# A change to a kernel

A Trainium2 kernel in raw Bass. Each change is traced through the code before it is run; then its result is given, and at the end why.

## The inputs

From the reference program:

~~~python
D_MODEL = 1024
BATCH = 1
SEQ = 512
DEPTH = 2
N_MEM = 256
D_MIX = D_MODEL
D_RWKV = D_MIX // 2
RW_HEAD = 64
RW_HEADS = D_RWKV // RW_HEAD
RW_W_RANK = 64
RW_A_RANK = 64
RW_G_RANK = 128
RW_V_RANK = 32
RW_SPLITS = [D_RWKV, 2 * D_RWKV, 3 * D_RWKV, 3 * D_RWKV + RW_W_RANK, 3 * D_RWKV + RW_W_RANK + RW_A_RANK]
RW_COLS = 3 * D_RWKV + RW_W_RANK + RW_A_RANK + RW_G_RANK
D_S5 = D_MIX - D_RWKV
S5_CH = 16
S5_GROUPS = D_S5 // S5_CH
S5_STATE = 64
D_IN = RW_COLS + D_S5
XA_HEADS = 4
XA_HEAD = D_MODEL // XA_HEADS
PEER_HEADS = 8
PEER_NKEYS = 128
PEER_N = PEER_NKEYS * PEER_NKEYS
PEER_DQ = 256
PEER_DHALF = PEER_DQ // 2
PEER_TOPK = 16
PEER_BLOCK = 128
RMS_EPS = 1e-6
GN_EPS = 64e-5
kernel_name = 'hybrid_rwkv7_s5_peer_memxattn'
~~~

The reference program's inputs, by name, type and shape:

~~~text
x: float32 [1, 512, 1024]
mem: float32 [1, 256, 1024]
norm_mix: float32 [2, 1024]
w_in: float32 [2, 1024, 2304]
rw_mu: float32 [2, 1792]
rw_w0: float32 [2, 512]
rw_w2: float32 [2, 64, 512]
rw_a0: float32 [2, 512]
rw_a2: float32 [2, 64, 512]
rw_g2: float32 [2, 128, 512]
rw_kk: float32 [2, 512]
rw_ka: float32 [2, 512]
rw_rk: float32 [2, 8, 64]
rw_v0: float32 [1, 512]
rw_v1: float32 [1, 1024, 32]
rw_v2: float32 [1, 32, 512]
rw_lnx_g: float32 [2, 512]
rw_lnx_b: float32 [2, 512]
s5_a_re: float32 [2, 32, 64]
s5_a_im: float32 [2, 32, 64]
s5_log_dt: float32 [2, 32]
s5_b_re: float32 [2, 32, 64, 16]
s5_b_im: float32 [2, 32, 64, 16]
s5_c_re: float32 [2, 32, 16, 64]
s5_c_im: float32 [2, 32, 16, 64]
s5_d: float32 [2, 512]
s5_glu_w: float32 [2, 512, 512]
s5_glu_b: float32 [2, 512]
s5_out_g: float32 [2, 512]
w_out: float32 [2, 1024, 1024]
norm_xa: float32 [2, 1024]
norm_mem: float32 [2, 1024]
xa_wq: float32 [2, 1024, 1024]
xa_wk: float32 [2, 1024, 1024]
xa_wv: float32 [2, 1024, 1024]
xa_wo: float32 [2, 1024, 1024]
norm_ffn: float32 [2, 1024]
peer_wq: float32 [2, 1024, 2048]
peer_keys: float32 [2, 8, 2, 128, 128]
peer_u: float32 [2, 16384, 1024]
peer_v: float32 [2, 16384, 1024]
norm_final: float32 [1024]
~~~

## The kernel

This version passes the check below. Parts that the changes do not touch are left out, as marked.

~~~python
import math
from contextlib import ExitStack
import concourse.bass as bass
from concourse import mybir
F32 = mybir.dt.float32
BF16 = mybir.dt.bfloat16
F32R = mybir.dt.float32r
ALU = mybir.AluOpType
ACT = mybir.ActivationFunctionType
AX = mybir.AxisListType
P = 128
D = 1024
KD = D // P
T = 512
DEPTH = 2
N_MEM = 256
D_HALF = 512
KH = D_HALF // P
RW_TILES = 14
IN_TILES = 18
HEADS, HEAD = 8, 64
CH = 64
NCH = T // CH
TB = T // P
S5_PAIRS = 16
S5_C = 16
SC = 8
SN = T // SC
XA_HEADS, XA_HEAD = 4, 256
PH, NKEY, TOPK = 8, 128, 16
HALF_KEYS = NKEY // 2
RMS_EPS, GN_EPS = 1e-6, 64e-5
# ... lines 33 to 47 left out
        self.sem, self.base, self.n = sem, 0, 0
    def at(self, n):
        return self.base + n
# ... lines 51 to 54 left out
        self.nc, self.ctx, self.dram, self.known = nc, ctx, dram, {}
        self.c, self.made = {}, 0
        self.xT = self.vec = self.vectors = None
# ... lines 58 to 73 left out
    def link(ins):
        s.n += 1
        ins.then_inc(s.sem, 1)
        engine.wait_ge(s.sem, s.n)
# ... lines 78 to 91 left out
        link(pool.affine_select(out=wide[:, k, :], in_=hm, compare_op=ALU.is_gt if strict else ALU.is_ge,
                                fill=0.0, base=0, pattern=[[1, P]], channel_multiplier=-1))
        both(c["gram_mask"][:, k, :], wide[:, k, :])
    link(pool.affine_select(out=wide[:, 0, :], in_=hm, compare_op=ALU.is_gt, fill=0.0, base=0,
                            pattern=[[-1, P]], channel_multiplier=1))
# ... lines 97 to 104 left out
        link(pool.affine_select(out=o[:, :, 1, :], in_=o[:, :, 1, :], compare_op=ALU.is_ge, fill=0.0,
                                base=0, pattern=[[-2 * b, P // (2 * b)], [0, b]], channel_multiplier=1))
        link(pool.affine_select(out=o[:, :, 1, :], in_=o[:, :, 1, :], compare_op=ALU.is_gt, fill=0.0,
                                base=b, pattern=[[2 * b, P // (2 * b)], [0, b]], channel_multiplier=-1))
# ... lines 109 to 113 left out
    link(pool.affine_select(out=ev, in_=ev, compare_op=ALU.not_equal, fill=1.0, base=-1,
                            pattern=[[-2, P // 2], [0, 1]], channel_multiplier=1))
# ... lines 116 to 118 left out
    squared, summed, meaned, rooted = (pg.counts(f"norm_{n}") for n in ("squared", "summed", "meaned", "rooted"))
# ... lines 120 to 124 left out
        root, rstd = (ctx.enter_context(pg.sbuf(n, [P, T], F32)) for n in ("final_root", "final_rstd"))
        ps = [ctx.enter_context(pg.psum(f"final_ps{b}", [P, T // 2], F32)) for b in range(2)]
        halves = [slice(h * T // 2, (h + 1) * T // 2) for h in range(2)]
# ... lines 128 to 179 left out
    at = VEC[name] + k
# ... lines 181 to 192 left out
        self.high, self.low = (pg.placed(f"{name}_x_{n}", [P, KD, T], F32R, at) for n, at in (("high", high), ("low", low)))
# ... lines 194 to 198 left out
def vec(pg, name):
    n = {"mu": RW_TILES}.get(name, KD if name.startswith("norm") else KH)
    return pg.vec[:, VEC[name]:VEC[name] + n]
def mixer(pg, layer):
    nc, dram = pg.nc, pg.dram
    def buf(own, name, shape):
        return own.enter_context(pg.sbuf(name, shape, F32))
    with ExitStack() as whole:
        mixT = buf(whole, "mixT", [P, KD, T])
        with ExitStack() as rw:
# ... lines 209 to 212 left out
            with ExitStack() as inner:
# ... lines 214 to 219 left out
                e_in = [m[n][:, :, :].rearrange("p t n -> p (t n)").rearrange("p (g a n) -> p g a n", g=4, a=2)
                        for n in ("kk", "lw", "cum", "v")]
                taps = m["ar"][:, :, :, :, :].rearrange("p t b a n -> p (t b a n)").rearrange("p (t k n) -> p t k n", t=4, n=P)
                u_by_step = m["rk"][:, 1].rearrange("p t n -> p (t n)").rearrange("p (t g n) -> p t g n", t=KH, g=4)
# ... lines 224 to 226 left out
                s_sum = buf(inner, "s5_sum", [P, 4, 4, 2, SN])
            rounded = {n: rw.enter_context(pg.sbuf(f"{n}_rounded", sh, F32R)) for n, sh in shared.items()}
            buf(rw, "states_kept", [P, 2, NCH, KH, HEAD])
            rounded["sum"] = rw.enter_context(pg.sbuf("sum_rounded", [P, KH, T], F32R))
            st["both"] = states
# ... lines 232 to 238 stand in the diff
    lw, cum, e, av, kk = (m[n] for n in ("lw", "cum", "e", "av", "kk"))
    rT, kT, gate, uT = rk[:, 0], rk[:, 1], mixT[:, 0:KH, :], mixT[:, KH:KD, :]
    p_end = m["p_end"]
    squared, summed, meaned, rooted = (pg.counts(f"norm_{n}") for n in ("squared", "summed", "meaned", "rooted"))
# ... lines 243 to 248 left out
    small_loaded, squashed, cleared = pg.counts("lora_loaded"), pg.counts("lora_squashed"), pg.counts("cleared")
    low, low_taken = pg.counts("lora_summed"), pg.counts("lora_taken")
    v1_summed, v1_taken, v2_summed, v2_taken = (pg.counts(n) for n in ("v1_summed", "v1_taken", "v2_summed", "v2_taken"))
    first_loaded, first_stored = pg.counts("v_first_loaded"), pg.counts("v_first_stored")
    kk_made, kk_squared, kk_summed, kk_rooted = (pg.counts(n) for n in ("kk_made", "heads_squared", "heads_summed", "heads_rooted"))
    kk_turned, kk_widened, kk_spread, kk_scaled = pg.counts("turned"), pg.counts("heads_widened"), pg.counts("spread"), pg.counts("kk_scaled")
# ... lines 255 to 257 left out
             [wag[:, i, :] for i in range(2)]
# ... lines 259 to 265 stand in the diff
        buf("in_x_room", [P, KD, T])
        raw = [buf(f"in_w{b}", [P, D]) for b in range(IN_RAW)]
        wh, wl = ([buf(f"in_w_{n}{b}", [P, D], F32R) for b in range(IN_SPLIT)] for n in ("high", "low"))
        raw_of = lambda j: first["raw"][j] if j < 2 else raw[j % IN_RAW]
# ... lines 270 to 285 stand in the diff
            def load(j):
# ... lines 287 to 291 left out
            sp.dma_start(wa[0:64], dram["w2"][layer]).then_inc(small_loaded.sem, 16)
            sp.dma_start(wa[64:128], dram["a2"][layer]).then_inc(small_loaded.sem, 16)
# ... lines 294 to 300 stand in the diff
                    sp.dma_start(dram["xa_k"][1][:, k0:k1, :], pg.k_out[:, k0:k1, :]).then_inc(k_stored.sem, 16)
                for l in range(DEPTH):
                    own = slice(l * S5_PAIRS, (l + 1) * S5_PAIRS)
# ... lines 304 to 310 left out
            if layer == 0:
# ... lines 312 to 314 left out
                sp.wait_ge(k_stored.sem, k_stored.at(16 * len(K_PARTS)))
# ... lines 316 to 321 stand in the diff
        @block.tensor
        def _(pe):
            def tile(j):
# ... lines 325 to 327 left out
                for n, k in enumerate(PLANE_ORDER):
# ... lines 329 to 333 left out
                    w = slice(k * P, (k + 1) * P)
# ... lines 335 to 352 stand in the diff
                    pe.wait_ge(small_loaded.sem, small_loaded.at(16 * small))
                if j in LORA_AFTER:
# ... lines 355 to 379 stand in the diff
                        if t >= 2:
                            pe.wait_ge(v2_taken.sem, v2_taken.at(t - 1))
                        pe.matmul(ps[(4, 7)[t % 2]][:, :], v2[:, t * P:(t + 1) * P], vl[:, :], start=True, stop=True) \
# ... lines 383 to 390 left out
        def _(act):
            def high(j):
# ... lines 393 to 395 left out
                    act.wait_ge(loaded[j % IN_RAW].sem, loaded[j % IN_RAW].at(16 * ((j - 2) // IN_RAW + 1)))
# ... lines 397 to 417 stand in the diff
                act.wait_ge(squares_added.sem, squares_added.at(n - 2))
# ... lines 419 to 421 left out
            act.activation(root, rstd, ACT.Sqrt).then_inc(rooted.sem, 1)
            for j in range(IN_TILES):
                if j + IN_SPLIT < IN_TILES:
                    high(j + IN_SPLIT)
                if j == 2:
                    act.wait_ge(shifted.sem, shifted.at(2))
                    act.activation(wag[:, 1, :], wag[:, 1, :], ACT.Sigmoid)
                    act.activation(wag[0:64, 0, :], wag[0:64, 0, :], ACT.Tanh).then_inc(squashed.sem, 1)
                if j in LORA_AFTER:
                    take_lora(j - 3, LORA_AFTER[j])
                if j in (5, 6):
                    for t in (2 * (j - 5), 2 * (j - 5) + 1):
                        act.wait_ge(kk_made.sem, kk_made.at(t + 1))
                        act.activation(kk_sq[:, t, :], kk[:, t, :], ACT.Square).then_inc(kk_squared.sem, 1)
                if j == 7:
                    act.wait_ge(logs_made.sem, logs_made.at(1))
                    act.activation(lw[:, :, :], lw[:, :, :], ACT.Exp, scale=DECAY_SCALE).then_inc(exps_made.sem, 1)
# ... lines 439 to 449 stand in the diff
                    act.wait_ge(b_made.sem, b_made.at(1))
                    for t in (0, 1) if j == 12 else (2, 3):
                        act.wait_ge(v2_summed.sem, v2_summed.at(t + 1))
                        act.activation(av[:, t, :], ps[(4, 7)[t % 2]][:, :], ACT.Sigmoid, bias=vec(pg, "v0")[:, t:t + 1]) \
                            .then_inc(v2_taken.sem, 1)
        @block.vector
        def _(dve):
# ... lines 457 to 508 left out
            dve.tensor_scalar(rstd, ps[7][:, :], 1.0 / D, RMS_EPS, ALU.mult, ALU.add).then_inc(meaned.sem, 1)
            if layer:
                dve.wait_ge(small_loaded.sem, small_loaded.at(16 * small))
                dve.tensor_tensor(v1[:, :, :], v1[:, :, :], gain.rearrange("p (k a) -> p k a", a=1).to_broadcast([P, KD, 32]), ALU.mult) \
                    .then_inc(v1_scaled.sem, 1)
            dve.wait_ge(rooted.sem, rooted.at(1))
            link(dve.reciprocal(rstd, root))
            dve.wait_ge(cleared.sem, cleared.at(1))
            for j in range(IN_TILES):
# ... lines 518 to 522 left out
                if 2 <= j < 6:
                    t = j - 2
# ... lines 525 to 531 stand in the diff
                        last = dve.tensor_tensor_scan(cum[:, t, :], pg.c["chunk_keep"][:, :], lw[:, t, :], 0.0, ALU.mult, ALU.add)
# ... lines 533 to 539 stand in the diff
                    dve.wait_ge(low_taken.sem, low_taken.at(12))
                    for t in range(KH):
                        last = dve.tensor_scalar(ka[:, t, :], av[:, t, :], -1.0, vec(pg, "ka")[:, t:t + 1], ALU.add, ALU.mult)
                    link(last)
# ... lines 544 to 551 stand in the diff
                    receive((2, 3))
                if j == 10:
                    for t in range(KH):
                        dve.wait_ge(kk_spread.sem, kk_spread.at(t + 1))
                        last = dve.tensor_tensor(kk[:, t, :], kk[:, t, :], wide[t][:, :], ALU.mult)
# ... lines 557 to 586 left out
                if j == 16:
                    dve.wait_ge(rk_summed.sem, rk_summed.at(1))
                    for t in range(KH):
                        last = dve.tensor_tensor(e[:, t, :], wide[t][:, :], v[:, t, :], ALU.mult)
                    link(last)
# ... lines 592 to 598 stand in the diff
    for s, n in ((v1_summed, 1), (v1_taken, 1), (v2_summed, KH), (v2_taken, KH), (first_loaded, 16)) if layer else \
# ... lines 600 to 618 left out
def rwkv_chunks(pg, layer, r, st, ps, e_in, first_taps, uT, u_by_step):
# ... lines 620 to 624 left out
    taps_loaded = pg.counts("s5_taps_loaded")
    with ExitStack() as ctx:
        def buf(name, shape):
            return [ctx.enter_context(pg.sbuf(f"{name}{s}", shape, F32)) for s in range(SEATS)]
        tok = buf("tok", [P, 2, 5, P])
        gram = buf("gram", [P, 4, 4, CH])
        low, inner = (buf(n, [P, 4, CH]) for n in ("low", "inner"))
# ... lines 632 to 634 left out
        halves = [(h, slice(64 * h, 64 * h + 64)) for h in range(2)]
# ... lines 636 to 803 left out
                        dve.tensor_tensor(st["rq"][:, p, tb * P:(tb + 1) * P].rearrange("p (c n) -> p c n", c=2), ends[:, :, q, 1, :],
                                          r["ar"][:, p, tb, 1, :].rearrange("p (c n) -> p c n", c=2), ALU.add)
# ... lines 806 to 852 left out
HALF_TILES = [("glu", i) for i in range(4)] + [("first", i) for i in range(7)] + [("second", i) for i in range(7)] + \
# ... lines 854 to 856 left out
MAP_PIECES = [(part, k0) for part in (1, 0) for k0 in (0, SC // 2)]
def mixer_tail(pg, layer, m, st, banks, e_in, u_by_step, s_sum, taps, rounded, mixT):
    nc, dram = pg.nc, pg.dram
    y, rq, hh, bonus = st["y"], st["rq"], st["hh"], m["e"]
# ... lines 861 to 867 left out
    squared, var_summed, varied, rooted = (pg.counts(n) for n in ("heads_squared", "heads_summed", "gn_varied", "heads_rooted"))
    turned, widened, spread, spread_taken = (pg.counts(n) for n in ("turned", "heads_widened", "spread", "gn_spread_taken"))
    in_loaded = [pg.counts(f"s5_in_loaded{t}") for t in range(4)]
    s_in, s_taken = pg.counts("s5_in_summed"), pg.counts("s5_in_taken")
    turns_loaded, taps_loaded = pg.counts("s5_loaded"), pg.counts("s5_taps_loaded")
    map_loaded, map_made = [pg.counts(f"s5_map_loaded{b}") for b in range(2)], pg.counts("s5_map_made")
    x_made, y_in, skipped, cleared = (pg.counts(n) for n in ("s5_states_made", "s5_y_summed", "s5_skipped", "cleared"))
# ... lines 875 to 884 left out
    with ExitStack() as ctx:
        def buf(name, shape, dt=F32):
# ... lines 887 to 898 stand in the diff
        both = rounded["ar"][:, :, :, :, :].rearrange("p t b a n -> p (t b a n)").rearrange("p (a t n) -> p a t n", a=2, n=T)
# ... lines 900 to 913 stand in the diff
        @block.sync
        def _(sp):
            def load(j):
                kind, i = HALF_TILES[j]
# ... lines 918 to 922 left out
            sp.wait_ge(taps_loaded.sem, taps_loaded.at(16))
            sp.dma_start(taps[:, 2:4], dram["s5_taps"][layer][:, 2:4]).then_inc(taps_loaded.sem, 16)
            sp.dma_start(taps[:, 0], dram["s5_taps"][layer][:, 0]).then_inc(taps_loaded.sem, 16)
            sp.dma_start(turns[:, :, :, :], dram["s5_turns"][layer]).then_inc(turns_loaded.sem, 16)
            for n in range(len(MAP_PIECES)):
                part, k0 = MAP_PIECES[n]
                if n >= 2:
                    sp.wait_ge(map_made.sem, map_made.at(n - 1))
                sp.dma_start(packed[n % 2][:, :, :, :], dram["s5_g"][layer][:, part, k0:k0 + SC // 2]).then_inc(map_loaded[n % 2].sem, 16)
# ... lines 932 to 934 left out
            for j in range(NHALF, len(HALF_TILES)):
                load(j)
                if j == 13:
                    sp.wait_ge(out_summed.sem, out_summed.at(1))
# ... lines 939 to 944 stand in the diff
            def taps_of(some):
                for j in some:
                    t, k = j // SC, j % SC
                    pe.matmul(yps[t][:, k:SC, :], taps[:, t, k, :], u8[:, t, 0:SC - k, :],
                              start=(k == 0), stop=False, skip_group_check=True)
            def half_tile(j, k0=0, k1=KH):
                kind, i = HALF_TILES[j]
# ... lines 952 to 965 left out
            halves = [(h, slice(64 * h, 64 * h + 64)) for h in range(2)]
            def s5_in(some):
                for j in some:
                    t, g, part = j // 8, j // 2 % 4, j % 2
                    if g == part == 0:
# ... lines 971 to 978 stand in the diff
                if n >= 2:
                    pe.wait_ge(stepped.sem, stepped.at(n - 1))
                for p in range(KH):
                    for h, hs in halves:
                        last = pe.matmul(step_ps[hs, p, :], st["f"][hs, n, p, :], hh[hs, n - 1, p, :], start=True, stop=True)
# ... lines 984 to 987 left out
            pe.wait_ge(taps_loaded.sem, taps_loaded.at(48))
            taps_of(range(2 * SC, 3 * SC))
            for t in range(KH):
                pe.wait_ge(s_taken.sem, s_taken.at(t + 1))
                for n in range(1, NCH):
                    for h, hs in halves:
                        last = pe.matmul(at_front[t][hs, n * CH:(n + 1) * CH], hh[hs, n - 1, t, :],
                                         rq[hs, t, n * CH:(n + 1) * CH], start=True, stop=True)
                last.then_inc(y_summed.sem, 1)
            taps_of(range(3 * SC, 3 * SC + 4))
            for t in range(KH):
                pe.wait_ge(y_added.sem, y_added.at(t + 1))
# ... lines 1000 to 1013 stand in the diff
                        q, rows = 4 * t + g, slice(32 * g, 32 * g + 32)
                        last = pe.matmul(yps[t][rows, k, :], out_map[part][:, k, q, :], x[:, part, q, 0:SN],
# ... lines 1016 to 1031 stand in the diff
            for t in range(KH):
                s5_out(t, 1).then_inc(y_in.sem, 1)
# ... lines 1034 to 1040 left out
            for j in range(4, 8):
                pe.wait_ge(skipped.sem, skipped.at(j - 3))
# ... lines 1043 to 1052 left out
        def _(act):
# ... lines 1054 to 1067 left out
            def widen(n):
                part, k0 = MAP_PIECES[n]
                act.wait_ge(map_loaded[n % 2].sem, map_loaded[n % 2].at(16 * (n // 2 + 1)))
                for h in range(2):
# ... lines 1072 to 1077 stand in the diff
            for g in range(4):
                act.activation(s_sum[:, :, g].rearrange("p t a n -> p t (a n)"), in_ps[g][:, :].rearrange("p (t n) -> p t n", n=P),
                               ACT.Copy).then_inc(s_taken.sem, 1)
# ... lines 1081 to 1085 left out
            for t in range(KH):
# ... lines 1087 to 1097 stand in the diff
                act.wait_ge(glu_high.sem, glu_high.at(2 * t + 1))
                split_high(act, rhs["glu"][0][:, t, :], yT[:, t, :]).then_inc(glu_high.sem, 1)
            for i in range(KH):
# ... lines 1101 to 1104 left out
                act.activation(glu[:, i, :], place["glu"][i][:, :], ACT.Sigmoid, bias=vec(pg, "glu_b")[:, i:i + 1]).then_inc(gated.sem, 1)
# ... lines 1106 to 1112 left out
            act.activation(rstd[:, :], rstd[:, :], ACT.Sqrt).then_inc(out_rooted.sem, 1)
# ... lines 1114 to 1124 left out
        def _(dve):
            link = linker(dve, vec_step)
            def low(j):
# ... lines 1128 to 1133 left out
            def turn(j):
                q = slice(8 * (j % 2), 8 * (j % 2) + 8)
                pairs = s_sum[:, :, :, :, :].rearrange("p t g a n -> p (t g) a n")[:, q]
                out, part, by = ((tmp[:, 0], 0, rotr), (tmp[:, 1], 1, roti), (sc[:, 0], 0, roti), (sc[:, 1], 1, rotr))[j // 2]
# ... lines 1138 to 1141 left out
            dve.wait_ge(turns_loaded.sem, turns_loaded.at(16))
# ... lines 1143 to 1145 left out
            for t in range(KH):
                dve.wait_ge(y_summed.sem, y_summed.at(t + 1))
                dve.tensor_tensor(y[:, t, CH:T], y[:, t, CH:T], at_front[t][:, CH:T], ALU.add).then_inc(y_added.sem, 1)
# ... lines 1149 to 1159 left out
            scan = lambda part: dve.tensor_tensor_scan(pairs(sc[:, part]), pairs(keep), pairs(rot[:, part]), 0.0, ALU.mult, ALU.add)
            scan(0)
# ... lines 1162 to 1171 stand in the diff
            dve.tensor_tensor(x[:, 1, :, 1:SN + 1], rot[:, 0], rot[:, 1], ALU.add).then_inc(x_made.sem, 1)
            for t in range(KH):
                dve.wait_ge(spread.sem, spread.at(t + 1))
                last = dve.scalar_tensor_tensor(out=y[:, t, :], in0=y[:, t, :], scalar=vec(pg, "lnx_g")[:, t:t + 1],
# ... lines 1176 to 1179 left out
            for t in range(KH):
                dve.wait_ge(y_in.sem, y_in.at(t + 1))
                dve.scalar_tensor_tensor(out=yT[:, t, :], in0=uT[:, t, :], scalar=vec(pg, "s5_d")[:, t:t + 1], in1=ps[4 + t][:, :],
                                         op0=ALU.mult, op1=ALU.add).then_inc(skipped.sem, 1)
# ... lines 1184 to 1221 left out
            def take(j):
                i = HALF_TILES[j][1]
                dve.wait_ge(summed.sem, summed.at(j + 1))
                dve.tensor_tensor(pg.xT[:, i, :], pg.xT[:, i, :], place["second"][i][:, :], ALU.add).then_inc(taken.sem, 1)
# ... lines 1226 to 1244 left out
            take(seconds[7])
# ... lines 1246 to 1252 stand in the diff
        s.passed(n)
    for j in range(len(HALF_TILES)):
        loaded[j % NHALF].passed(16)
SMALL = 24
RING = 4
KGROUPS = {"b": ((0, 4), (4, 8)), "c": ((0, 3), (3, 6), (6, 9))}
PROLOGUE_TILES = [(x, l, i) for x, l in (("k", 0), ("v", 0), ("v", 1), ("k", 1)) for i in range(KD)]
# ... lines 1260 to 1263 left out
def prologue(pg):
    nc, c, dram = pg.nc, pg.c, pg.dram
    LQ = DEPTH * S5_PAIRS
    basics_made, made, cleared, taps_cleared = (pg.counts(n) for n in ("basics_made", "constants_made", "cleared", "taps_cleared"))
    pool_step, vec_step = pg.counts("pool_step"), pg.counts("vec_step")
    vec_loaded, small_loaded, raw_loaded = pg.counts("vectors_loaded"), pg.counts("s5_small_loaded"), pg.counts("s5_loaded")
# ... lines 1270 to 1272 left out
    squared, summed, meaned, rooted = (pg.counts(f"norm_{n}") for n in ("squared", "summed", "meaned", "rooted"))
# ... lines 1274 to 1287 left out
    with ExitStack() as ctx:
        def buf(name, shape):
            return ctx.enter_context(pg.sbuf(name, shape, F32))
# ... lines 1291 to 1295 left out
        root, rstd = buf("mem_root", [P, N_MEM]), buf("mem_rstd", [P, N_MEM])
# ... lines 1297 to 1299 left out
        small = buf("s5_small", [P, SMALL, LQ])
# ... lines 1301 to 1306 left out
        both = buf("s5_both", [P, 2, 4, S5_PAIRS, 16])
# ... lines 1308 to 1325 left out
            sp.dma_start(pg.vectors[:, :, :], dram["vec"].rearrange("l p n -> p l n")).then_inc(vec_loaded.sem, 16)
# ... lines 1327 to 1362 left out
                    sp.dma_start(pg.xT[:, k:k + 2, :], dram["xT"][:, k:k + 2, :]).then_inc(x_loaded.sem, 16)
# ... lines 1364 to 1727 left out
            split_low(dve, ahead_tile["low"][:, :], ahead_tile["raw"][0][:, :], ahead_tile["high"][:, :]).then_inc(low_made.sem, 1)
# ... lines 1729 to 1746 left out
XA_RING, XA_OWN = 3, 4
XA_UNITS = [(hd, tb) for hd in range(XA_HEADS) for tb in range(TB)]
def cross_attention(pg, layer):
    nc, dram = pg.nc, pg.dram
# ... lines 1751 to 1758 left out
    squared, squares_summed, meaned, rooted = (pg.counts(f"norm_{n}") for n in ("squared", "summed", "meaned", "rooted"))
# ... lines 1760 to 1764 left out
        def buf(name, shape, offset, dt=F32):
            return pg.placed(name, shape, dt, offset)
        v, kT, qT = buf("xa_v", [P, 2, D], 41376), buf("xa_k", [P, KD, N_MEM], 49568), buf("xa_q", [P, KD, T], 57760)
        ahead, after = pg.to_xa, pg.to_peer
# ... lines 1769 to 1772 left out
        probT, rstd, root = buf("xa_probT", [P, 2, 2, T], 90528), buf("xa_rstd", [P, T], 188960), buf("xa_root", [P, T], 191008)
        prob, stats = buf("xa_prob", [P, 2, N_MEM], 193056), buf("xa_stats", [P, 3, units], 195104)
        ps = [ctx.enter_context(pg.psum(f"xa_ps{b}", [P, T], F32)) for b in range(8)]
# ... lines 1776 to 2023 left out
RAWQ = 4
# ... lines 2025 to 2042 left out
DOWN = list(range(NKEY - KEPT, NKEY)) + list(range(NKEY - KEPT))
# ... lines 2044 to 2058 left out
STREAM = stream_order()
UPS = len(STREAM)
# ... lines 2061 to 2077 left out
    onehots_made, spread, gates_taken = pg.counts("onehots_made"), pg.counts("spread"), pg.counts("gates_taken")
# ... lines 2079 to 2083 left out
    squared, meaned, rooted, squares_summed = (pg.counts(f"norm_{n}") for n in ("squared", "meaned", "rooted", "summed"))
# ... lines 2085 to 2087 left out
    after, follows = pg.to_front, layer + 1 < DEPTH
# ... lines 2089 to 2096 left out
        def buf(name, shape, dt=F32, own=ctx):
            return own.enter_context(pg.sbuf(name, shape, dt))
# ... lines 2099 to 2109 left out
        row = [buf(f"row{b}", [P, D]) for b in range(NROW)]
# ... lines 2111 to 2141 left out
        ps = [ctx.enter_context(pg.psum(f"peer_ps{b}", [P, T], F32)) for b in range(KD)]
# ... lines 2143 to 2315 left out
                pe.matmul(ps[k][:, TD:T], own_sum[:, k * P:(k + 1) * P], pg.c["ident"][:, :], start=True, stop=True).then_inc(own_turned.sem, 1)
# ... lines 2317 to 2662 left out
                split_low(dve, ahead_tile["low"][:, :], ahead_tile["raw"][0][:, :], ahead_tile["high"][:, :]).then_inc(low_made.sem, 1)
# ... lines 2664 to 2697 left out
def build(nc, dram, out):
    with ExitStack() as ctx:
        def keep(name, shape, dt=F32):
            return ctx.enter_context(nc.sbuf_tensor(name, shape, dt))
        pg = Program(nc, ctx, dram)
        pg.xT = keep("xT", [P, KD, T])
        pg.vectors = keep("vec", [P, DEPTH, NVEC])
# ... lines 2705 to 2708 left out
        pg.to_front = Ahead(pg, "front", 212960, 143904, (115232, 117280), 113184)
        for high, low, raw1, of in ((45472, 61856, 57760, 0), (45472, 49568, 53664, 1)):
            pg.front_tile.append({"raw": [pg.placed(f"front_tile{of}_w{b}", [P, D], F32, at) for b, at in ((0, 41376), (1, raw1))],
                                  "high": pg.placed(f"front_tile{of}_high", [P, D], F32R, high),
                                  "low": pg.placed(f"front_tile{of}_low", [P, D], F32R, low)})
        pg.rot, pg.keep = pg.placed("s5_rot", [P, 2, DEPTH * S5_PAIRS, SN], F32, 70176), pg.placed("s5_keep", [P, DEPTH * S5_PAIRS, SN], F32, 86560)
        pg.k_out = pg.placed("mem_sq", [P, KD, N_MEM], F32, 49568)
        prologue(pg)
        pg.to_xa = Ahead(pg, "xa", 207648, 143904, (224032,), 226080)
        pg.to_peer = Ahead(pg, "peer", 212960, 196576, (147680,), 145632)
        pg.xa_tile = [pg.placed(f"xa_first_{n}", [P, D], dt, at)
                      for n, dt, at in (("w", F32, 176672), ("high", F32R, 168480), ("low", F32R, 172576))]
        pg.peer_tiles = [pg.placed(f"peer_tile{b}", [P, D], F32, 74144 + b * 4096) for b in range(NRAW)]
        pg.peer_split = [pg.placed(f"peer_tile_{n}", [P, D], F32R, at) for n, at in (("high", 86432), ("low", 98720))]
        for layer in range(DEPTH):
# ... lines 2724 to 2776 left out
    dram, sent = {}, {}
# ... lines 2778 to 2780 left out
        dram[name] = nc.dram_tensor(f"in_{name}", v.shape, mybir.dt.from_np(v.dtype), kind="ExternalInput").ap()
# ... lines 2782 to 2786 left out
        dram[name] = nc.dram_tensor(name, shape, F32, kind="Internal").ap()
# ... lines 2788 to 2791 left out
~~~

## The check

Each version is built for the chip and then run in the instruction-level simulator with its race detector on. The run must end, and the outputs must be finite and agree with the reference within bounds. A version can fail by a data race, a semaphore race, a deadlock, NaN or inf, wrong values, a read of memory that it has not written, or a refusal by the build. The simulator fills memory that was never written with NaN and refuses most reads of bytes that still belong to an earlier tile.

## Change 1, to the kernel above

~~~diff
--- before.py
+++ after.py
@@ -232,7 +232,14 @@
             mixer_tail(pg, layer, m, st, banks, e_in, u_by_step, s_sum, taps, rounded, mixT)
 IN_ORDER = (12, 13, 4, 5, 6, 7, 0, 1, 2, 3, 8, 9, 10, 11, 14, 15, 16, 17)
 IN_RAW, IN_SPLIT, IN_ZB = 3, 3, 3
-LORA_AFTER = {3: "w", 4: "a", 5: "g"}
+LORA_AFTER = {3: (("w", 0), ("a", 0), ("w", 1), ("a", 1)), 4: (("w", 2), ("a", 2), ("w", 3), ("a", 3)),
+              5: tuple(("g", t) for t in range(4))}
+def head_rows(act, pg, out):
+    for tb in range(TB):
+        rows = slice(32 * tb, 32 * tb + 32)
+        own = pg.c["ident"][rows, 32 * tb:32 * tb + 2 * KH].rearrange("p (h a) -> p h a", a=1)
+        last = act.activation(out[rows, :].rearrange("p (h n) -> p h n", n=HEAD), own.to_broadcast([32, 2 * KH, HEAD]), ACT.Copy)
+    return last
 def front(pg, layer, m):
     nc, dram = pg.nc, pg.dram
     mixT, v, rk, wag, ar = m["mixT"], m["v"], m["rk"], m["wag"], m["ar"]
@@ -259,7 +266,7 @@
     gain, mu = vec(pg, "norm_mix"), vec(pg, "mu")
     ahead, first, ready = pg.to_front, pg.front_tile[layer], READY[layer]
     place = lambda j: (2, 3, 0, 1)[j] if j < 4 else j % 2
-    small = 3 + 2 * (layer > 0)
+    small = 3 + 5 * (layer > 0)
     with ExitStack() as ctx:
         def buf(name, shape, dt=F32):
             return ctx.enter_context(pg.sbuf(name, shape, dt))
@@ -270,16 +277,17 @@
         high_of = lambda j: wh[j % IN_SPLIT] if j else first["high"]
         low_of = lambda j: wl[j % IN_SPLIT] if j else first["low"]
         zb = [buf(f"zb{b}", [P, T + 1]) for b in range(IN_ZB)]
-        turned = buf("kk_root", [P, TB, 2 * KH])
+        turned, pick = buf("kk_root", [P, P]), buf("kk_pick", [P, 62])
         root, rstd = v[:, 0, :], buf("in_rstd", [P, T])[:, :]
         scratch = ar[:, :, :, :, :].rearrange("p t b a n -> p (t b a n)").rearrange("p (x t n) -> p x t n", x=2, n=T)
         kk_sq, ka = scratch[:, 0], scratch[:, 1]
         wa, g2 = scratch[:, 1, 0, :], scratch[:, 1, 1, :]
         if layer:
-            v1, v2, vl = buf("v1", [P, KD, 32]), buf("v2", [32, T]), buf("vl", [32, T])
+            v1, v2, vl = buf("v1", [P, KD, 32]), buf("v2", [P, T]), buf("vl", [P, T])
         ps = [ctx.enter_context(pg.psum(f"front_ps{b}", [P, T], F32)) for b in range(8)]
         wide = [ps[b] for b in (2, 3, 5, 6)]
-        sums = ps[4][:, 0:TB * 2 * KH].rearrange("p (b h) -> p b h", b=TB)
+        lora_ps = wide
+        sums = ps[4][:, 0:P]
         block = ctx.enter_context(nc.Block())
         @block.sync
         def _(sp):
@@ -294,7 +302,8 @@
             sp.dma_start(g2, dram["g2"][layer]).then_inc(small_loaded.sem, 16)
             if layer:
                 sp.dma_start(v1[:, :, :], dram["v1"][layer - 1]).then_inc(small_loaded.sem, 16)
-                sp.dma_start(v2[:, :], dram["v2"][layer - 1]).then_inc(small_loaded.sem, 16)
+                for c in range(4):
+                    sp.dma_start(v2[32 * c:32 * c + 32, :], dram["v2"][layer - 1]).then_inc(small_loaded.sem, 16)
             load(4)
             if layer == 0:
                 for k0, k1 in K_PARTS:
@@ -316,6 +325,7 @@
                 sp.wait_ge(turns_stored.sem, turns_stored.at(32 * DEPTH))
         @block.gpsimd
         def _(pool):
+            pool.memset(pick[:, :], 0.0)
             for b in range(IN_ZB):
                 last = pool.memset(zb[b][:, 0:1], 0.0)
             last.then_inc(cleared.sem, 1)
@@ -335,18 +345,18 @@
                     last = product(pe, ps[place(j)][:, :], (high_of(j)[:, w], low_of(j)[:, w]), (ahead.high[:, k, :], ahead.low[:, k, :]),
                                    n == 0, n == KD - 1)
                 last.then_inc(in_summed.sem, 1)
-            def lora(n, kind):
+            def lora(n, some):
                 pe.wait_ge(squashed.sem, squashed.at(1))
                 if n == 0:
                     pe.wait_ge(in_taken.sem, in_taken.at(2))
-                for t in range(KH):
-                    x = 4 * n + t
-                    if x >= 2:
-                        pe.wait_ge(low_taken.sem, low_taken.at(x - 1))
+                for i, (kind, t) in enumerate(some):
+                    x = 4 * n + i
+                    if x >= 4:
+                        pe.wait_ge(low_taken.sem, low_taken.at(x - 3))
                     cols = slice(t * P, (t + 1) * P)
                     lhs, rhs = {"w": (wa[0:64, cols], wag[0:64, 0, :]), "a": (wa[64:128, cols], wag[64:128, 0, :]),
                                 "g": (g2[:, cols], wag[:, 1, :])}[kind]
-                    pe.matmul(ps[2 + x % 2][:, :], lhs, rhs, start=True, stop=True).then_inc(low.sem, 1)
+                    pe.matmul(lora_ps[x % 4][:, :], lhs, rhs, start=True, stop=True).then_inc(low.sem, 1)
             for j in range(IN_TILES):
                 tile(j)
                 if j == 2:
@@ -355,25 +365,29 @@
                     if j == 5 and layer:
                         pe.wait_ge(v1_scaled.sem, v1_scaled.at(1))
                         for k in range(KD):
-                            last = pe.matmul(ps[7][0:32, :], v1[:, k, :], pg.xT[:, k, :], start=(k == 0), stop=(k == KD - 1))
+                            last = pe.matmul(ps[7][32 * (k % 4):32 * (k % 4) + 32, :], v1[:, k, :], pg.xT[:, k, :],
+                                             start=(k < 4), stop=(k >= 4))
                         last.then_inc(v1_summed.sem, 1)
                         pe.wait_ge(v1_summed.sem, v1_summed.at(1))
                     lora(j - 3, LORA_AFTER[j])
                 if j == 7:
                     pe.wait_ge(kk_squared.sem, kk_squared.at(KH))
-                    heads = pg.c["head_ones"][:, :].rearrange("p (h n) -> p h n", n=HEAD)[:, :, 0]
+                    pe.wait_ge(cleared.sem, cleared.at(2))
                     for tb in range(TB):
                         for t in range(KH):
-                            last = pe.matmul(sums[:, tb, 2 * t:2 * t + 2], kk_sq[:, t, tb * P:(tb + 1) * P], heads, start=True, stop=True)
+                            last = pe.matmul(sums[32 * t:32 * t + 32, :], pick[:, 30 - 2 * tb:62 - 2 * tb], kk_sq[:, t, tb * P:(tb + 1) * P],
+                                             start=(tb == 0), stop=(tb == TB - 1))
                     last.then_inc(kk_summed.sem, 1)
                 if j == 9:
+                    pe.wait_ge(kk_turned.sem, kk_turned.at(1))
                     pe.wait_ge(kk_widened.sem, kk_widened.at(1))
                     pe.wait_ge(low_taken.sem, low_taken.at(12))
-                    for t in range(KH):
-                        for tb in range(TB):
-                            last = pe.matmul(wide[t][:, tb * P:(tb + 1) * P], kk_sq[:, tb, t * P:(t + 1) * P], pg.c["ident"][:, :],
-                                             start=True, stop=True)
-                        last.then_inc(kk_spread.sem, 1)
+                    for tb in range(TB):
+                        for t in range(KH):
+                            rows = slice(32 * t, 32 * t + 32)
+                            last = pe.matmul(wide[t][:, tb * P:(tb + 1) * P], kk_sq[rows, 0, tb * P:(tb + 1) * P], turned[rows, :], start=True, stop=True)
+                            if tb == TB - 1:
+                                last.then_inc(kk_spread.sem, 1)
                 if j in (11, 14) and layer:
                     pe.wait_ge(v1_taken.sem, v1_taken.at(1))
                     for t in (0, 1) if j == 11 else (2, 3):
@@ -397,21 +411,24 @@
                 if j >= IN_SPLIT:
                     act.wait_ge(in_summed.sem, in_summed.at(j - IN_SPLIT + 1))
                 split_high(act, high_of(j)[:, :], raw_of(j)[:, :]).then_inc(high_made.sem, 1)
-            def take_lora(n, kind):
-                for t in range(KH):
-                    x = 4 * n + t
+            def take_lora(n, some):
+                for i, (kind, t) in enumerate(some):
+                    x = 4 * n + i
                     act.wait_ge(low.sem, low.at(x + 1))
                     if kind == "g":
                         if layer and t == 0:
                             act.wait_ge(v1_summed.sem, v1_summed.at(1))
-                        act.activation(gate[:, t, :], ps[2 + x % 2][:, :], ACT.Copy).then_inc(low_taken.sem, 1)
+                        act.activation(gate[:, t, :], lora_ps[x % 4][:, :], ACT.Copy).then_inc(low_taken.sem, 1)
                     else:
                         out, bias = {"w": (lw, "w0"), "a": (av, "a0")}[kind]
                         if layer == 0 and kind == "a" and t == 0:
                             act.wait_ge(turns_stored.sem, turns_stored.at(32 * DEPTH))
-                        act.activation(out[:, t, :], ps[2 + x % 2][:, :], ACT.Sigmoid, bias=vec(pg, bias)[:, t:t + 1]) \
+                        act.activation(out[:, t, :], lora_ps[x % 4][:, :], ACT.Sigmoid, bias=vec(pg, bias)[:, t:t + 1]) \
                             .then_inc(low_taken.sem, 1)
             high(1)
+            act.wait_ge(cleared.sem, cleared.at(1))
+            act.activation(pick[:, 30:32], pg.c["head_ones"][:, :].rearrange("p (h n) -> p h n", n=HEAD)[:, :, 0], ACT.Copy) \
+                .then_inc(cleared.sem, 1)
             for n in range(ready["highs"], KD):
                 scaled_high(act, pg, ahead, "norm_mix", PLANE_ORDER[n], layer).then_inc(x_high_made.sem, 1)
             for n in range(ready["squares"], KD):
@@ -439,11 +456,8 @@
                     act.activation(e[:, :, :], cum[:, :, :], ACT.Exp, scale=DECAY_SCALE).then_inc(exps_made.sem, 1)
                 if j == 8:
                     act.wait_ge(kk_summed.sem, kk_summed.at(1))
-                    act.activation(turned[:, :, :], sums, ACT.Sqrt).then_inc(kk_rooted.sem, 1)
-                    act.wait_ge(kk_turned.sem, kk_turned.at(1))
-                    act.activation(kk_sq.rearrange("p b (h n) -> p b h n", n=HEAD),
-                                   turned[:, :, :].rearrange("p b (h a) -> p b h a", a=1).to_broadcast([P, TB, 2 * KH, HEAD]), ACT.Copy) \
-                        .then_inc(kk_widened.sem, 1)
+                    act.activation(turned[:, :], sums, ACT.Sqrt).then_inc(kk_rooted.sem, 1)
+                    head_rows(act, pg, kk_sq[:, 0, :]).then_inc(kk_widened.sem, 1)
                     act.wait_ge(exps_made.sem, exps_made.at(2))
                     act.activation(cum[:, :, :], cum[:, :, :], ACT.Exp, scale=-DECAY_SCALE).then_inc(exps_made.sem, 1)
                 if j in (12, 15) and layer:
@@ -525,7 +539,7 @@
                     dve.wait_ge(shifted.sem, shifted.at(j + 1))
                     dve.tensor_scalar(kk[:, t, :], kT[:, t, :], vec(pg, "kk")[:, t:t + 1], None, ALU.mult).then_inc(kk_made.sem, 1)
                 if j == 5:
-                    dve.wait_ge(low_taken.sem, low_taken.at(4))
+                    dve.wait_ge(low_taken.sem, low_taken.at(8))
                     if layer == 0:
                         dve.wait_ge(turns_stored.sem, turns_stored.at(32 * DEPTH))
                     for t in range(KH):
@@ -533,7 +547,7 @@
                     link(last)
                 if j == 6 and layer:
                     dve.wait_ge(v1_summed.sem, v1_summed.at(1))
-                    dve.tensor_tensor(vl[:, :], ps[7][0:32, :], rstd[0:32], ALU.mult).then_inc(v1_taken.sem, 1)
+                    dve.tensor_tensor(vl[:, :], ps[7][:, :], rstd, ALU.mult).then_inc(v1_taken.sem, 1)
                 if j == 6:
                     dve.tensor_tensor(lw[:, :, :], cum[:, :, :], lw[:, :, :], ALU.subtract).then_inc(logs_made.sem, 1)
                 if j == 7:
@@ -544,8 +558,8 @@
                     link(dve.scalar_tensor_tensor(out=kT, in0=ka, scalar=1.0, in1=kT, op0=ALU.add, op1=ALU.mult))
                 if j == 8:
                     dve.wait_ge(kk_rooted.sem, kk_rooted.at(1))
-                    link(dve.tensor_scalar(turned[:, :, :], turned[:, :, :], 1e-12, None, ALU.max))
-                    dve.reciprocal(turned[:, :, :], turned[:, :, :]).then_inc(kk_turned.sem, 1)
+                    link(dve.tensor_scalar(turned[:, :], turned[:, :], 1e-12, None, ALU.max))
+                    dve.reciprocal(turned[:, :], turned[:, :]).then_inc(kk_turned.sem, 1)
                 if j == 9:
                     dve.wait_ge(exps_made.sem, exps_made.at(2))
                     link(dve.tensor_copy(p_end[:, :, :], chunks(e[:, :, :])[:, :, :, CH - 1]))
@@ -592,7 +606,7 @@
     for s, n in ((squared, KD), (summed, 1), (meaned, 1), (rooted, 1), (v1_scaled, 1 if layer else 0), (x_high_made, KD), (x_low_made, KD),
                  (squares_added, KD - 1), (first_raw_loaded[0], 16), (first_raw_loaded[1], 16),
                  (high_made, IN_TILES), (low_made, IN_TILES), (in_summed, IN_TILES), (in_taken, IN_TILES), (shifted, RW_TILES),
-                 (small_loaded, 16 * small), (squashed, 1), (cleared, 1), (low, 12), (low_taken, 12), (kk_made, KH), (kk_squared, KH),
+                 (small_loaded, 16 * small), (squashed, 1), (cleared, 2), (low, 12), (low_taken, 12), (kk_made, KH), (kk_squared, KH),
                  (kk_summed, 1), (kk_rooted, 1), (kk_turned, 1), (kk_widened, 1), (kk_spread, KH), (kk_scaled, 1), (logs_made, 1), (exps_made, 3),
                  (rk_made, 1), (rk_summed, 1), (heads_scaled, 1), (b_made, 1)):
         s.passed(n)
@@ -887,12 +901,13 @@
             return ctx.enter_context(pg.sbuf(name, shape, dt))
         turns, x = buf("s5_turns", [P, 3, S5_PAIRS, SN]), buf("s5_x", [P, 2, S5_PAIRS, SN + 1])
         wl = [buf(f"half_low{b}", [P, HT], F32R) for b in range(NHALF)]
-        first_high, root, rstd = buf("first_high", [P, KH, T], F32R), buf("gn_root", [P, TB, 2 * KH]), buf("glu_rstd", [P, T])
+        first_high, rstd = buf("first_high", [P, KH, T], F32R), buf("glu_rstd", [P, T])
         rot, sc, tmp = (flat(m[n][:, :, :]).rearrange("p (a q n) -> p a q n", a=2, n=SN) for n in ("kk", "lw", "cum"))
         out_map = [st["both"][:, :, :, :, :].rearrange("p a c t n -> p (a c t n)").rearrange("p (k q c) -> p k q c", k=SC, c=32),
                    buf("s5_map", [P, SC, S5_PAIRS, 32])]
         packed = [buf("s5_map_packed", [P, SC // 2, S5_PAIRS, 16]),
                   m["wag"][:, :, :].rearrange("p a n -> p (a n)").rearrange("p (k q c) -> p k q c", k=SC // 2, c=16)]
+        root, pick = buf("gn_root", [P, P]), buf("gn_pick", [P, 62])
         raw = [flat(m["v"][:, :, :])[:, b * HT:(b + 1) * HT] for b in range(NHALF)]
         wh = [flat(rounded["rk"][:, 1])[:, b * HT:(b + 1) * HT] for b in range(NHALF)]
         glu_rhs = [rounded[n][:, :, :] for n in ("kk", "lw")]
@@ -900,14 +915,13 @@
         rhs = {"glu": glu_rhs, "second": [both[:, 0], both[:, 1]],
                "first": [first_high[:, :, :], rounded["sum"][:, :, :]]}
         glu = turns[:, :, :, :].rearrange("p a q n -> p (a q n)")[:, 0:KH * T].rearrange("p (t n) -> p t n", n=T)
-        wide = rq.rearrange("p t n -> p (t n)").rearrange("p (b n) -> p b n", n=T)
         rotr, roti, keep = (turns[:, j] for j in range(3))
         ps = [banks[b // 2][:, b % 2, :] for b in TAIL_BANKS]
         at_front = [ps[b] for b in (1, 2, 3, 0)]
         step_ps = ps[4][:, 0:KH * HEAD].rearrange("p (t n) -> p t n", n=HEAD)
         in_ps = at_front
         yps = [ps[4 + t][:, :].rearrange("p (s n) -> p s n", s=SC) for t in range(KH)]
-        sums = ps[0][:, 0:TB * 2 * KH].rearrange("p (b h) -> p b h", b=TB)
+        sums = ps[0][:, 0:P]
         place = {"glu": at_front, "first": [ps[b] for b in (4, 5, 6, 7, 1, 2, 3, 0)]}
         place["second"] = place["first"]
         block = ctx.enter_context(nc.Block())
@@ -939,6 +953,7 @@
                     sp.dma_start(pg.xa_tile[0][:, :], dram["xa_wq"][layer, 0]).then_inc(ahead_loaded.sem, 16)
         @block.gpsimd
         def _(pool):
+            pool.memset(pick[:, :], 0.0)
             pool.memset(x[:, :, :, 0:1], 0.0).then_inc(cleared.sem, 1)
         @block.tensor
         def _(pe):
@@ -971,8 +986,9 @@
                         pe.wait_ge(in_loaded[t].sem, in_loaded[t].at(IN_LOADS[t]))
                     bank = in_ps[g][:, t * P:(t + 1) * P].rearrange("p (a n) -> p a n", a=2)
                     for b in range(2):
-                        last = pe.matmul(bank[:, part, :], e_in[t][:, g, part, b * P:(b + 1) * P], u_by_step[:, t, g, b * SN:(b + 1) * SN],
-                                         start=(b == 0), stop=(b == 1))
+                        for h, hs in halves:
+                            last = pe.matmul(bank[hs, part, :], e_in[t][:, g, part, b * P + 64 * h:b * P + 64 * h + 64],
+                                             u_by_step[:, t, g, b * SN:(b + 1) * SN], start=(b == 0), stop=(b == 1))
                 return last
             groups, each = 4 * 4 * 2, -(-4 * 4 * 2 // (NCH - 2))
             for n in range(1, NCH - 1):
@@ -1000,14 +1016,13 @@
                 pe.matmul(at_front[t][:, :], pg.c["head_ones"][:, :], y[:, t, :], start=True, stop=True).then_inc(mean_summed.sem, 1)
             taps_of(range(3 * SC + 4, 4 * SC))
             pe.wait_ge(squared.sem, squared.at(KH))
-            heads = pg.c["head_ones"][:, :].rearrange("p (h n) -> p h n", n=HEAD)[:, :, 0]
+            pe.wait_ge(cleared.sem, cleared.at(2))
             for tb in range(TB):
                 for t in range(KH):
-                    last = pe.matmul(sums[:, tb, 2 * t:2 * t + 2], rq[:, t, tb * P:(tb + 1) * P], heads, start=True, stop=True)
-                if tb < TB - 1:
-                    taps_of(range(tb, tb + 1))
+                    last = pe.matmul(sums[32 * t:32 * t + 32, :], pick[:, 30 - 2 * tb:62 - 2 * tb], rq[:, t, tb * P:(tb + 1) * P],
+                                     start=(tb == 0), stop=(tb == TB - 1))
             last.then_inc(var_summed.sem, 1)
-            taps_of(range(TB - 1, SC))
+            taps_of(range(0, SC))
             def s5_out(t, part):
                 for k in range(SC):
                     for g in range(4):
@@ -1016,16 +1031,17 @@
                                          start=False, stop=part == 1, skip_group_check=True)
                 return last
             pe.wait_ge(map_made.sem, map_made.at(len(MAP_PIECES)))
-            pe.wait_ge(cleared.sem, cleared.at(1))
             pe.wait_ge(x_made.sem, x_made.at(1))
             s5_out(0, 0)
             s5_out(1, 0)
+            pe.wait_ge(turned.sem, turned.at(1))
             pe.wait_ge(widened.sem, widened.at(1))
-            for t in range(KH):
-                for tb in range(TB):
-                    last = pe.matmul(at_front[t][:, tb * P:(tb + 1) * P], wide[:, tb, t * P:(t + 1) * P], pg.c["ident"][:, :],
-                                     start=True, stop=True)
-                last.then_inc(spread.sem, 1)
+            for tb in range(TB):
+                for t in range(KH):
+                    rows = slice(32 * t, 32 * t + 32)
+                    last = pe.matmul(at_front[t][:, tb * P:(tb + 1) * P], rq[rows, 0, tb * P:(tb + 1) * P], root[rows, :], start=True, stop=True)
+                    if tb == TB - 1:
+                        last.then_inc(spread.sem, 1)
             s5_out(2, 0)
             s5_out(3, 0)
             pe.wait_ge(x_made.sem, x_made.at(2))
@@ -1072,6 +1088,9 @@
                     last = act.activation(out_map[part][:, k0:k0 + SC // 2, :, 16 * h:16 * h + 16], packed[n % 2][:, :, :, :], ACT.Copy,
                                           scale=pg.c["head_ones"][:, HEAD * h:HEAD * h + 1])
                 last.then_inc(map_made.sem, 1)
+            act.wait_ge(cleared.sem, cleared.at(1))
+            act.activation(pick[:, 30:32], pg.c["head_ones"][:, :].rearrange("p (h n) -> p h n", n=HEAD)[:, :, 0], ACT.Copy) \
+                .then_inc(cleared.sem, 1)
             widen(0)
             widen(1)
             act.wait_ge(s_in.sem, s_in.at(1))
@@ -1087,11 +1106,8 @@
                 act.wait_ge(centred.sem, centred.at(t + 1))
                 act.activation(rq[:, t, :], y[:, t, :], ACT.Square).then_inc(squared.sem, 1)
             act.wait_ge(varied.sem, varied.at(1))
-            act.activation(root[:, :, :], root[:, :, :], ACT.Sqrt).then_inc(rooted.sem, 1)
-            act.wait_ge(turned.sem, turned.at(1))
-            act.activation(wide.rearrange("p b (h n) -> p b h n", n=HEAD),
-                           root[:, :, :].rearrange("p b (h a) -> p b h a", a=1).to_broadcast([P, TB, 2 * KH, HEAD]), ACT.Copy) \
-                .then_inc(widened.sem, 1)
+            act.activation(root[:, :], root[:, :], ACT.Sqrt).then_inc(rooted.sem, 1)
+            head_rows(act, pg, rq[:, 0, :]).then_inc(widened.sem, 1)
             for t in range(KH):
                 act.wait_ge(skipped.sem, skipped.at(t + 1))
                 act.activation(yT[:, t, :], yT[:, t, :], ACT.Gelu_apprx_tanh).then_inc(glu_high.sem, 1)
@@ -1162,10 +1178,10 @@
             link(scan(1))
             dve.tensor_tensor(tmp[:, 0], sc[:, 0], rotr, ALU.mult)
             dve.wait_ge(var_summed.sem, var_summed.at(1))
-            dve.tensor_scalar(root[:, :, :], sums, 1.0 / HEAD, GN_EPS, ALU.mult, ALU.add).then_inc(varied.sem, 1)
+            dve.tensor_scalar(root[:, :], sums, 1.0 / HEAD, GN_EPS, ALU.mult, ALU.add).then_inc(varied.sem, 1)
             link(dve.tensor_tensor(tmp[:, 1], sc[:, 1], roti, ALU.mult))
             dve.wait_ge(rooted.sem, rooted.at(1))
-            dve.reciprocal(root[:, :, :], root[:, :, :]).then_inc(turned.sem, 1)
+            dve.reciprocal(root[:, :], root[:, :]).then_inc(turned.sem, 1)
             dve.tensor_tensor(x[:, 0, :, 1:SN + 1], tmp[:, 0], tmp[:, 1], ALU.subtract).then_inc(x_made.sem, 1)
             dve.tensor_tensor(rot[:, 0], sc[:, 0], roti, ALU.mult)
             link(dve.tensor_tensor(rot[:, 1], sc[:, 1], rotr, ALU.mult))
@@ -1246,7 +1262,7 @@
             dve.wait_ge(taken.sem, taken.at(KD))
     for s, n in ((moved, NCH - 2), (stepped, NCH - 2), (y_summed, KH), (y_added, KH), (mean_summed, KH), (centred, KH), (squared, KH),
                  (var_summed, 1), (varied, 1), (rooted, 1), (turned, 1), (widened, 1), (spread, KH), (spread_taken, KH),
-                 (turns_loaded, 16), (taps_loaded, 48), (map_loaded[0], 32), (map_loaded[1], 32), (map_made, len(MAP_PIECES)), (x_made, 2), (y_in, KH), (skipped, KH), (cleared, 1),
+                 (turns_loaded, 16), (taps_loaded, 48), (map_loaded[0], 32), (map_loaded[1], 32), (map_made, len(MAP_PIECES)), (x_made, 2), (y_in, KH), (skipped, KH), (cleared, 2),
                  (high_made, len(HALF_TILES)), (low_made, len(HALF_TILES)), (summed, len(HALF_TILES)), (taken, KD),
                  (glu_high, 2 * KH), (glu_low, KH), (mix_made, KD), (mix_high, KD), (mix_low, KD), (gated, KH), (multiplied, KH), (gated_added, KH - 1),
                  (s_in, 1), (s_taken, 4), *((in_loaded[t], IN_LOADS[t]) for t in range(4)), (out_squared, KH), (out_summed, 1), (out_meaned, 1), (out_rooted, 1)):
~~~

### Trace

1. Hunks in order.
- `LORA_AFTER` interleaves w and a. The new `head_rows` copies `ident` columns into a [P, T] buffer, by quadrant.
- `small` is 3 or 8.
- `turned` becomes [P, P], `pick` [P, 62] is new, `v2` and `vl` become [P, T], `lora_ps` = banks 2, 3, 5, 6, `sums` = `ps[4][:, 0:P]`.
- `v2` is loaded four times.
- Pool gains a memset of `pick` with no increment.
- PE `lora` uses four banks.
- PE: v1 sum over four quadrants of `ps[7]`, new `sums` groups, spread matmuls from row tiles.
- ACT: `take_lora`, the write of `pick[:, 30:32]`, Sqrt with `head_rows`.
- DVE: `low_taken.at(8)`, full `vl`, reshaped `turned`. `cleared` is passed 2.
- Tail: `root` [P, P], `pick`, memset, `s5_in` in halves, new sums and spread, `cleared` is passed 2.

2. `small_loaded`. Layer 0 has w2, a2, g2: 3 DMAs, 48. Layer 1 adds v1 and four v2: 8 DMAs, 128 = 16·8. Both printed waits take the full count. The four v2 DMAs write disjoint partitions.

3. `cleared` in `front`. Pool's last zb memset gives 1. ACT waits `at(1)` and its copy gives 2. DVE waits `cleared.at(1)`. Can ACT's increment meet that wait? It follows ACT's own wait for 1, so value 1 is always Pool's. PE waits `at(2)`, which needs both. The total of 2 matches `passed`. The tail counts the same way, and the removed `cleared.at(1)` on PE is replaced by the earlier `at(2)`.

4. Is `pool.memset(pick[:, :], 0.0)` ordered before ACT's write and PE's read? It carries no increment. The increment sits on a later memset of another buffer: the third zb column in `front`, `x[:, :, :, 0:1]` in the tail. The Trainium skill, GPSIMD Engine Reference, states that core k serves its own 16 partitions of every instruction, starts the next one when its share is finished, and that an instruction completes when all eight cores have drained their writes. Each core therefore handles its `pick` rows before its rows of the later memset, and the increment waits for all cores. The `zb` loop before the change uses `last.then_inc` in the same form. ACT's write is behind `cleared.at(1)` and PE's read behind `at(2)`.

5. LoRA banks. x = 0..11 goes to bank (2, 3, 5, 6)[x % 4]. x = 4 waits `low_taken.at(1)` (reader of x = 0), x = 7 waits 4, x = 11 waits 8 (reader of x = 7). Each reuse follows its reader. Banks 2 and 3 held tiles 0 and 1, covered by `in_taken.at(2)`. Banks 5 and 6 are newly used from j = 3. The printed lines show only `wide` using them, at j = 9 behind `low_taken.at(12)`. The norm sum is read from `ps[7]`. Any earlier use of 5 or 6 is in lines left out.

6. Order of w and a. The w tiles are now x = 0, 2, 4, 6, so the scan needs count 7, and DVE waits 8. Can that wait close a cycle? ACT `take_lora(1)` at j = 4 needs PE's lora after `tile(4)`, which needs only DVE work of earlier j. At layer 0 ACT now waits `turns_stored` at x = 1, inside j = 3, where it used to wait in j = 4. The stores are issued by SP after `load(4)`. That load precedes ACT's `high(4)` at j = 1, so it does not depend on ACT reaching j = 3. Does the wait still guard every `av` write? ("a", 0) is the first one, so it does. The writes to `lw[:, 1..3]` now come later than before.

7. v1 sum. k = 0..3 start quadrants 0..3 of `ps[7]`, and k = 4..7 add onto quadrants 0..3 and stop. Does a start clear another open group? The Trainium skill, PSUM — Partial Sum Buffer, gives the zero region as bank × written quadrants and calls groups in different quadrants of one bank independent. M = 32 writes exactly one quadrant. All 128 partitions × 512 columns are written, so `vl = ps[7] * rstd` reads written data. `rstd` is [P, T]. The v2 matmul then contracts 128 rows, and with four copies of v2 it adds the four partial sums. The product is the same as before.

8. `sums`. Quadrant t, lhsT `pick[:, 30-2tb:62-2tb]`, 32 wide. tb = 0 takes columns 30..61 with the ones at local 0, 1. tb = 1 takes 28..59 with ones at 2, 3. tb = 3 takes 24..55 with ones at 6, 7. Row 32t + 2tb + h holds the sum for tile t, block tb, head h. Rows 8..31 of each quadrant are 0. The four groups are open together in separate quadrants, with K = 128 in all of them, so they are column tiles only. `ps[4]` is next written at j = 11, after PE's `kk_turned` wait at j = 9, which follows the Sqrt read.

9. Zero rows. In `front`: Sqrt(0) = 0, max with 1e-12, reciprocal 1e12, which is finite. In the tail: 0/64 + 64e-5, Sqrt, reciprocal near 39.5. No inf reaches the next matmul, where these rows meet zeros.

10. `head_rows`. Row 32q + i gets `ident[32q+i, 32q+c]` for c = 0..7, each spread over 64 columns, so 1 in columns 64i..64i+63 for i < 8. Input and output start in the same quadrant, and all 128 × 512 elements are written. The spread takes lhsT columns tb·128 + m, with c = 2tb + m // 64. This gives out[m, n] = `turned[32t + 2tb + m//64, n]`, the value for head m // 64 and token tb·128 + n. That is the right factor.

11. Does `head_rows` overwrite data still being read? `kk_sq[:, 0, :]` is read by the sums matmuls, and ACT waits `kk_summed.at(1)` first. In the tail ACT waits `varied`, which follows DVE's `var_summed` wait. ACT's earlier Square writes lie behind the same chain. ACT loses its wait on `kk_turned` and `turned`. It no longer reads those buffers there, and PE now carries both waits. `widened` is on the last of four ACT copies, and the ACT queue is strict FIFO.

12. Spread matmuls. K = 32 at row tile 32t, and the output goes to bank `wide[t]` or `at_front[t]`, so each row tile has its own bank. Operands of tile t start at the same partition, 0, 32, 64 or 96, which are the allowed positions. The single matmuls with start on disjoint columns accumulate nothing. `spread` counts t = 0..3 at tb = 3, and matmuls complete in program order. The tail spread overwrites `ps[0]`, which holds `sums`, after `turned.at(1)`, and that follows DVE's read of `sums`. Neighbouring `s5_out` writes go to `ps[4+t]`. The DVE reads of `wide[t]` wait for the last write to that bank.

13. `s5_in`. For each part: b = 0 starts half 0 (quadrants 0, 1), then half 1 (quadrants 2, 3), and b = 1 adds to both. The second start does not touch the first half's quadrants. Part 1 starts after part 0 has stopped. The weight columns b·128 + 64h.. match output rows 64h.., so the values are unchanged.

14. `taps_of(range(0, SC))` now runs whole after the sums, into `yps[0]` = `ps[4]`, with k = 0 first and later than before. The order relative to `s5_out(0, 0)` is kept.

15. Space. `front` grows by 384 + 248 bytes per partition, because `v2` and `vl` already reserved 2048 bytes on every partition. The tail grows by 632 bytes, and `root` moves behind `packed`. The placed buffers sit at fixed offsets. The lines that fix the stack total are left out, so overlap cannot be summed.

16. Weighing. Counts, accumulation groups, index maps and finiteness all close on printed lines. The riskiest new access is the `pick` memset with no increment of its own, closed by `act.wait_ge(cleared.sem, cleared.at(1))` on the later Pool memset. Next come the earlier use of banks 5 and 6, the open groups sharing a bank by quadrant, and the small shift in SBUF addresses. No fault follows from the printed lines, so the forecast is a pass.

Verdict before the run: it passes the check (chance of passing: 66 in 100).

### Result

The version passed the check. It also gave the right result on a Trainium2 chip.

## Why change 1 passed

A near version failed with a data race:

~~~text
PsumBankConflict: PSUM bank conflict (core 0): PE WRITE(front_ps2_102) and the earlier PE WRITE(front_ps2_102) both use PSUM bank 2, partitions 0-31, and nothing orders them: the earlier instruction is PE instruction #662 and engine PE is only synchronized with PE instructions through #637. PSUM collision: two Tensor Engine matmuls from different row tiles (stationary operands at SBUF partitions 0 and 32, tiling mode 32x128) write the same PSUM bank quadrant (partitions 0-127 and 0-127) without ordering. The PE array runs different row tiles of one tiling mode concurrently; on trn2 this is NRT error 1004 (PSUM_COLLISION) at 4 or more fp32 columns per matmul and silently wrong sums at 1-2 col [cut]
~~~

From that version to this one:

~~~diff
--- before.py
+++ after.py
@@ -374,8 +374,8 @@
                     pe.wait_ge(kk_squared.sem, kk_squared.at(KH))
                     pe.wait_ge(cleared.sem, cleared.at(2))
-                    for t in range(KH):
-                        for tb in range(TB):
-                            last = pe.matmul(sums[32 * tb:32 * tb + 32, :], pick[:, 30 - 2 * t:62 - 2 * t], kk_sq[:, t, tb * P:(tb + 1) * P],
-                                             start=(t == 0), stop=(t == KH - 1))
+                    for tb in range(TB):
+                        for t in range(KH):
+                            last = pe.matmul(sums[32 * t:32 * t + 32, :], pick[:, 30 - 2 * tb:62 - 2 * tb], kk_sq[:, t, tb * P:(tb + 1) * P],
+                                             start=(tb == 0), stop=(tb == TB - 1))
                     last.then_inc(kk_summed.sem, 1)
                 if j == 9:
@@ -383,9 +383,10 @@
                     pe.wait_ge(kk_widened.sem, kk_widened.at(1))
                     pe.wait_ge(low_taken.sem, low_taken.at(12))
-                    for t in range(KH):
-                        for tb in range(TB):
-                            last = pe.matmul(wide[t][:, tb * P:(tb + 1) * P], kk_sq[32 * tb:32 * tb + 32, 0, t * P:(t + 1) * P], turned[32 * tb:32 * tb + 32, :],
-                                             start=True, stop=True)
-                        last.then_inc(kk_spread.sem, 1)
+                    for tb in range(TB):
+                        for t in range(KH):
+                            rows = slice(32 * t, 32 * t + 32)
+                            last = pe.matmul(wide[t][:, tb * P:(tb + 1) * P], kk_sq[rows, 0, tb * P:(tb + 1) * P], turned[rows, :], start=True, stop=True)
+                            if tb == TB - 1:
+                                last.then_inc(kk_spread.sem, 1)
                 if j in (11, 14) and layer:
                     pe.wait_ge(v1_taken.sem, v1_taken.at(1))
@@ -1017,8 +1018,8 @@
             pe.wait_ge(squared.sem, squared.at(KH))
             pe.wait_ge(cleared.sem, cleared.at(2))
-            for t in range(KH):
-                for tb in range(TB):
-                    last = pe.matmul(sums[32 * tb:32 * tb + 32, :], pick[:, 30 - 2 * t:62 - 2 * t], rq[:, t, tb * P:(tb + 1) * P],
-                                     start=(t == 0), stop=(t == KH - 1))
+            for tb in range(TB):
+                for t in range(KH):
+                    last = pe.matmul(sums[32 * t:32 * t + 32, :], pick[:, 30 - 2 * tb:62 - 2 * tb], rq[:, t, tb * P:(tb + 1) * P],
+                                     start=(tb == 0), stop=(tb == TB - 1))
             last.then_inc(var_summed.sem, 1)
             taps_of(range(0, SC))
@@ -1036,9 +1037,10 @@
             pe.wait_ge(turned.sem, turned.at(1))
             pe.wait_ge(widened.sem, widened.at(1))
-            for t in range(KH):
-                for tb in range(TB):
-                    last = pe.matmul(at_front[t][:, tb * P:(tb + 1) * P], rq[32 * tb:32 * tb + 32, 0, t * P:(t + 1) * P], root[32 * tb:32 * tb + 32, :],
-                                     start=True, stop=True)
-                last.then_inc(spread.sem, 1)
+            for tb in range(TB):
+                for t in range(KH):
+                    rows = slice(32 * t, 32 * t + 32)
+                    last = pe.matmul(at_front[t][:, tb * P:(tb + 1) * P], rq[rows, 0, tb * P:(tb + 1) * P], root[rows, :], start=True, stop=True)
+                    if tb == TB - 1:
+                        last.then_inc(spread.sem, 1)
             s5_out(2, 0)
             s5_out(3, 0)
~~~

The most exposed place is the spread matmul, whose K = 32 operands start at partitions 0, 32, 64 and 96, four row tiles. The rule comes from a skill page: the Trainium skill, PSUM — Partial Sum Buffer, states that different row tiles must not write one bank at the same time and that software has to keep them apart. The message agrees.

Here `rows = slice(32 * t, 32 * t + 32)` and the output `wide[t]` share the index t, so each bank gets writes from one row tile only. The tail pairs `rq[rows, ...]` with `at_front[t]` the same way.

The near version read `kk_sq[32 * tb:32 * tb + 32, ...]` into `wide[t]`. For t = 0 that is bank 2, and tb = 0 and tb = 1 put the stationary operand at partitions 0 and 32 with no wait between them. The message names `front_ps2_102`, those two partitions and tiling mode 32x128, which fits that pair. At 128 columns per matmul this is the error 1004 case. The tail had the same pattern (the message names only the bank in `front`).

The sums loops had to change with it: `sums[32 * t:32 * t + 32, :]` puts tile t in quadrant t, the rows that the spread reads. Before the change the spread used 128-row operands against `ident`, so the spread had no row tiles.

The trace in hindsight. Step 12 decided it: "each row tile has its own bank". Steps 8 and 10 confirmed the matching row map 32t + 2tb + h.

Step 4 reasoned from the GpSimd page to the later memset's increment; the race detector accepted that order, and the chip run gave the right result. Steps 5 (earlier use of banks 5 and 6), 6 (where the stores behind `turns_stored` are issued, and what `load(4)` waits on) and 15 (SBUF total) rested on left-out lines. The pass settles them for the build and the simulator: no conflict, no cycle, no lack of space.

To carry over. When a change turns full-height matmuls into K = 32 matmuls at different start partitions, check that the index choosing the operand rows also chooses the PSUM bank or the quadrant written, or that a wait or an explicit drain separates the writes.
